# A change to a kernel

A Trainium2 kernel in raw Bass. Each change is traced through the code before it is run; then its result is given, and at the end why.

## The inputs

From the reference program:

~~~python
D_MODEL = 1024
BATCH = 1
SEQ = 1024
DEPTH = 1
CHUNK = 64
QBLOCK = 128
EPS = 1e-6
GLA_HEADS = 4
GLA_DK = 64
GLA_DV = 128
GLA_GATE_RANK = 16
GLA_GATE_NORMALIZER = 16.0
GLA_LOG_GATE_MIN = -1.0
MLA_HEADS = 8
MLA_Q_RANK = 256
MLA_KV_RANK = 128
MLA_NOPE = 64
MLA_ROPE = 32
MLA_V = 64
ROPE_BASE = 10000.0
GLA_QK_W = GLA_HEADS * GLA_DK
GLA_V_W = GLA_HEADS * GLA_DV
D_PROJ = 2 * GLA_QK_W + 2 * GLA_V_W + GLA_GATE_RANK + MLA_Q_RANK + MLA_KV_RANK + MLA_ROPE
D_MIX = GLA_V_W + MLA_HEADS * MLA_V
D_FF = 4 * D_MODEL
kernel_name = 'hymba_gla_mla_sqrelu_chunk_causal'
_drawn_inputs = setup_inputs
def setup_inputs(seed: int = 0) -> dict:
    key = jax.random.key(seed)
    ks = jax.random.split(key, 20)
    f32 = jnp.float32
    def w(k, shape, fan_in):
        return jax.random.normal(k, shape, f32) * fan_in ** -0.5
    def gain(k, shape):
        return 1.0 + 0.05 * jax.random.normal(k, shape, f32)
    x = jax.random.normal(ks[0], (BATCH, SEQ, D_MODEL), f32)
    offset = jax.random.randint(ks[1], (BATCH, 1), 0, 64, dtype=jnp.int32) * CHUNK
    positions = (offset + jnp.arange(SEQ, dtype=jnp.int32)[None, :]).astype(jnp.int32)
    return {
        'x': x,
        'positions': positions,
        'attn_norm': gain(ks[2], (DEPTH, D_MODEL)),
        'w_in': w(ks[3], (DEPTH, D_MODEL, D_PROJ), D_MODEL),
        'w_gate_up': w(ks[4], (DEPTH, GLA_GATE_RANK, GLA_QK_W), GLA_GATE_RANK),
        'b_gate': 0.1 * jax.random.normal(ks[5], (DEPTH, GLA_QK_W), f32),
        'gla_out_norm': gain(ks[6], (DEPTH, GLA_DV)),
        'q_a_norm': gain(ks[7], (DEPTH, MLA_Q_RANK)),
        'w_uq': w(ks[8], (DEPTH, MLA_Q_RANK, MLA_HEADS * (MLA_NOPE + MLA_ROPE)), MLA_Q_RANK),
        'kv_a_norm': gain(ks[9], (DEPTH, MLA_KV_RANK)),
        'w_ukv': w(ks[10], (DEPTH, MLA_KV_RANK, MLA_HEADS * (MLA_NOPE + MLA_V)), MLA_KV_RANK),
        'q_head_norm': gain(ks[11], (DEPTH, MLA_NOPE + MLA_ROPE)),
        'k_head_norm': gain(ks[12], (DEPTH, MLA_NOPE + MLA_ROPE)),
        'w_out': w(ks[13], (DEPTH, D_MIX, D_MODEL), D_MIX),
        'mlp_norm': gain(ks[14], (DEPTH, D_MODEL)),
        'w_up': w(ks[15], (DEPTH, D_MODEL, D_FF), D_MODEL),
        'w_down': w(ks[16], (DEPTH, D_FF, D_MODEL), D_FF),
    }
def setup_inputs(seed=0):
    import zlib
    import numpy as np
    out = dict(_drawn_inputs(seed))
    spreads = {}
    factors = {'b_gate': 15.71,
     'q_a_norm': 8.0,
     'kv_a_norm': 7.91,
     'q_head_norm': 8.0,
     'k_head_norm': 8.0,
     'w_gate_up': 7.217,
     'gla_out_norm': 8.0,
     'mlp_norm': 4.596}
    for name, (base, spread) in spreads.items():
        noise = np.random.default_rng([zlib.crc32(name.encode()), seed]).standard_normal(out[name].shape)
        drawn = base * np.exp(spread * noise) if base else spread * noise
        out[name] = jnp.asarray(drawn.astype(out[name].dtype))
    for name, factor in factors.items():
        out[name] = (out[name] * factor).astype(out[name].dtype)
    return out
~~~

## The kernel

This version passes the check below. Parts that the changes do not touch are left out, as marked.

~~~python
from contextlib import ExitStack
import concourse.bass as bass
from concourse import mybir
F32 = mybir.dt.float32
F32R = mybir.dt.float32r
I32 = mybir.dt.int32
ALU = mybir.AluOpType
ACT = mybir.ActivationFunctionType
AX = mybir.AxisListType
P = 128
T, D, FF = 1024, 1024, 4096
NB = T // P
KT = D // P
W = 512
# ... lines 15 to 17 left out
GH, GDK, GDV, GR = 4, 64, 128, 16
GT = GH * GDK // P
GATE_NORM, LOG_GATE_MIN = 16.0, -1.0
MH, QR, KVR, NOPE, ROPE, MV = 8, 256, 128, 64, 32, 64
DQK = NOPE + ROPE
# ... lines 23 to 40 left out
def layer(nc, x, positions, attn_norm, w_in, w_gate_up, b_gate, gla_out_norm, q_a_norm, w_uq,
# ... lines 42 to 49 left out
    with ctx:
        ctx.enter_context(nc.allow_non_contiguous_dma(reason="gains and positions of a few KB, laid by partition"))
        def sem(name):
            return ctx.enter_context(nc.semaphore(name))
        base = -(-nc.sbuf_base // 64) * 64
        KB = 1024
        def at(name, shape, offset, dt=F32):
            return nc.alloc_sbuf_tensor_at(name, shape, dt, offset=base + offset)
        A, B, X, E, RAW, GB, C = 0, 64 * KB, 128 * KB, 160 * KB, 192 * KB, 200 * KB, 204 * KB
        a_hi = at("a_hi", [P, KT, T], A, F32R)
        a_lo = at("a_lo", [P, KT, T], A + 32 * KB, F32R)
# ... lines 61 to 83 left out
        z_stage = at("z_stage", [P, 2, W], 170 * KB)
        zm = at("zm", [P, NB, ZM], 174 * KB)
        tanh_g = at("tanh_g", [P, W], 188 * KB)
        junk = at("junk", [P, QR], 190 * KB)
        gqk = at("gqk", [P, 2, DQK], GB)
        gn = at("gn", [P, GDV], GB + 768)
        wgate = at("wgate", [GR, GH * GDK], GB + 1280)
        zv = at("zv", [P, NB, W], B)
        zg = at("zg", [P, NB, W], 80 * KB)
        m_p = at("m_p", [P, 2, T], 96 * KB)
        m_v = at("m_v", [P, NB, MH * MV], 128 * KB)
        m_qT = at("m_qT", [DQK, 2, T], 144 * KB)
        m_kT = at("m_kT", [DQK, 2, T], 152 * KB)
        m_pT = at("m_pT", [P, 2, NB, P], 160 * KB)
        g_q, g_k, g_qs, g_ks, g_ke, g_qf = (at(f"g_{name}", [P, 2, GT, P], 168 * KB + 2 * KB * n)
                                            for n, name in enumerate(("q", "k", "qs", "ks", "ke", "qf")))
        sc = at("sc", [P, GH, P], 180 * KB)
# ... lines 101 to 106 stand in the diff
        xs = at("xs", [P, NB, D], X)
        act_hi = at("act_hi", [P, FT, T], E, F32R)
        act_lo = at("act_lo", [P, FT, T], E + 16 * KB, F32R)
        xn2 = at("xn2", [P, 2, D], E + 24 * KB)
        relu = at("relu", [P, 2, W], GB)
        q_d = nc.dram_tensor("q_heads", (MH, DQK, T), F32, kind="Internal").ap()
        k_d = nc.dram_tensor("k_heads", (MH, DQK, T), F32, kind="Internal").ap()
        v_d = nc.dram_tensor("v_heads", (NB, P, MH * MV), F32, kind="Internal").ap()
        z_d = nc.dram_tensor("z_gla", (2, NB, P, W), F32, kind="Internal").ap()
        place = [C]
        def small(name, shape, dt=F32):
            size = 4
            for n in shape[1:]:
                size *= n
            t = at(name, shape, place[0], dt)
            place[0] += -(-size // 32) * 32
            return t
        ident = small("ident", [P, P])
        causal = small("causal", [P, P], I32)
        cos = small("cos", [P, NB, HALF])
        sin = small("sin", [P, NB, HALF])
        pos = small("pos", [P, NB], I32)
        minus_half = small("minus_half", [P, 2 * MH])
        bg = small("bg", [P, GT])
        ga = small("ga", [P, 3])
        ssq = small("ssq", [P, 2, NB])
        rstd = small("rstd", [P, 2, NB])
        decay = small("decay", [P, GT, NB])
        g_ss = small("g_ss", [P, GH])
        g_rs = small("g_rs", [P, GH])
        c_ss = small("c_ss", [P, NB, 2])
        c_rs = small("c_rs", [P, NB, 2])
# ... lines 139 to 146 stand in the diff
            return ps[0:parts, n, :].rearrange("p (h c) -> p h c", c=P)
        x_in = [sem(f"x_in{b}") for b in range(NB)]
        raw_in = [sem(f"raw_in{s}") for s in range(RING)]
        gain_in, consts_in, phase_in, mla_w_in = sem("gain_in"), sem("consts_in"), sem("phase_in"), sem("mla_w_in")
        stored = sem("stored")
        ident_ready, pool_step, dve_step, act_step = sem("ident_ready"), sem("pool_step"), sem("dve_step"), sem("act_step")
        whi_done, wlo_done = sem("whi_done"), sem("wlo_done")
        ssq_ready, rstd_ready, xn_ready = sem("ssq_ready"), sem("rstd_ready"), sem("xn_ready")
        xT_ready, ahi_done, alo_done = sem("xT_ready"), sem("ahi_done"), sem("alo_done")
        z_ready, z_out = sem("z_ready"), sem("z_out")
        gqk_ready = sem("gqk_ready")
        rope_arg, rope_ready = sem("rope_arg"), sem("rope_ready")
        slice_free = sem("slice_free")
        qkT_ready, qkT_out, gateT_ready, gateT_out = sem("qkT_ready"), sem("qkT_out"), sem("gateT_ready"), sem("gateT_out")
        logit_ready, logit_out, softplus_ready = sem("logit_ready"), sem("logit_out"), sem("softplus_ready")
        from_mid, to_last, g_exp = sem("from_mid"), sem("to_last"), sem("g_exp")
        qs_ready, ke_ready, keT_ready, keT_out = sem("qs_ready"), sem("ke_ready"), sem("keT_ready"), sem("keT_out")
        tanh_ready, ones_ready = sem("tanh_ready"), sem("ones_ready")
        scT_ready, sc_ready, sc_zero, kv_ready, state_ready = sem("scT_ready"), sem("sc_ready"), sem("sc_zero"), sem("kv_ready"), sem("state_ready")
        o_ready, osq_ready, g_ss_ready, g_rs_ready, og_ready = sem("o_ready"), sem("osq_ready"), sem("g_ss_ready"), sem("g_rs_ready"), sem("og_ready")
        ogT_ready, g_mix_hi, g_mix_lo, cum_ready = sem("ogT_ready"), sem("g_mix_hi"), sem("g_mix_lo"), sem("cum_ready")
        qf_ready = sem("qf_ready")
        c_ss_ready, c_rs_ready, c_ready = sem("c_ss_ready"), sem("c_rs_ready"), sem("c_ready")
        cT_ready, cT_out, qkv_ready, qkv_out = sem("cT_ready"), sem("cT_out"), sem("qkv_ready"), sem("qkv_out")
        kpe_ready, sq_ready, h_ss_ready, h_rs_ready, qk_ready = sem("kpe_ready"), sem("sq_ready"), sem("h_ss_ready"), sem("h_rs_ready"), sem("qk_ready")
        headT_ready, qT_out, kT_out = sem("headT_ready"), sem("qT_out"), sem("kT_out")
        q_stored, k_stored, v_stored = sem("q_stored"), sem("k_stored"), sem("v_stored")
        z_stored = [sem(f"z_stored{n}") for n in range(2)]
# ... lines 175 to 182 stand in the diff
        block = ctx.enter_context(nc.Block())
        def raw_value(q, k):
# ... lines 185 to 200 stand in the diff
            def piece(q, k, src):
                if not (isinstance(q, int) and q == 0 and k < RING):
                    sp.wait_ge(wlo_done, KT * q + k - RING + 1)
                sp.dma_start(raw[:, k % RING, 0:src.shape[-1]], src).then_inc(raw_in[k % RING], 16)
            def in_piece(q, k):
                if q == 0:
                    piece(0, k, w_in_d[k, :, C_MLA:C_MLA + MLA_W])
                    sp.dma_start(raw[:, k % RING, MLA_W:ZM],
                                 w_in_d[k, :, C_GATE:C_GATE + GR]).then_inc(raw_in[k % RING], 16)
                else:
                    c = (C_V, C_G, C_QK)[q - 1]
# ... lines 212 to 233 stand in the diff
                        in_piece(q + 1, k)
                if q == 0:
                    sp.wait_ge(alo_done, 2 * NB)
                    sp.dma_start(m_uq[:, :, :], w_uq[0].rearrange("(k p) n -> p k n", p=P)).then_inc(mla_w_in, 16)
                    sp.dma_start(m_ukv[:, :], w_ukv[0]).then_inc(mla_w_in, 16)
# ... lines 239 to 242 left out
                        in_piece(q + 1, k)
                else:
# ... lines 245 to 263 stand in the diff
            sp.dma_start(zv[:, :, :], z_d[0].rearrange("b p n -> p b n")).then_inc(zv_in, 16)
            sp.dma_start(zg[:, :, :], z_d[1].rearrange("b p n -> p b n")).then_inc(zg_in, 16)
            for h in range(2, MH):
                head(h)
            sp.wait_ge(pv_done, len(STEPS))
            for b in range(NB):
                sp.dma_start(xs[:, b, :], x_d[b]).then_inc(x_in[b], 16)
# ... lines 271 to 282 left out
            for b in range(NB):
                sp.wait_ge(y_bank_free, 4 + 2 * NB * (FG - 1) + 2 * b + 2)
                sp.dma_start(out_d[b], xs[:, b, :]).then_inc(stored, 16)
            sp.wait_ge(stored, 16 * NB)
        @block.gpsimd
        def _(pool):
            steps = [0]
            def step(ins):
                steps[0] += 1
                ins.then_inc(pool_step, 1)
                pool.wait_ge(pool_step, steps[0])
            def rsqrt(dst, src, n, ready):
                step(pool.tensor_scalar(dst, src, 1.0 / n, EPS, ALU.mult, ALU.add))
                pool.tensor_tensor(dst, dst, minus_half[:, 0:dst.shape[-1]], ALU.pow).then_inc(ready, 1)
# ... lines 297 to 300 left out
            def low_part_at(half, count, k):
                pool.wait_ge(whi_done, count + k + 1)
                pool.tensor_tensor(w_lo[:, half, k, :], raw[:, k % RING, :],
                                   w_hi[:, half, k, :].bitcast(F32), ALU.subtract).then_inc(wlo_done, 1)
# ... lines 305 to 338 left out
            pool.dma_start(gqk[:, 0, :], q_head_norm[0].partition_broadcast(P)).then_inc(phase_in, 16)
            pool.dma_start(gqk[:, 1, :], k_head_norm[0].partition_broadcast(P)).then_inc(phase_in, 16)
            pool.dma_start(gn[:, :], gla_out_norm[0].partition_broadcast(P)).then_inc(phase_in, 16)
            pool.dma_start(wgate[:, :], w_gate_up[0]).then_inc(phase_in, 16)
# ... lines 343 to 353 stand in the diff
                    else:
                        pool.wait_ge(alo_done, 2 * NB)
# ... lines 356 to 362 stand in the diff
            for q in range(IN_GROUPS):
                for b in range(NB):
# ... lines 365 to 369 left out
            pool.wait_ge(kT_out, NB)
            pool.memset(sc[:, :, :], 0.0).then_inc(sc_zero, 1)
            pool.memset(state[:, :, :, :], 0.0).then_inc(sc_zero, 1)
            def decays(c):
                pool.wait_ge(qkT_out, c + 1)
                pool.wait_ge(g_exp, 4 * c + 3)
                pool.tensor_tensor(g_ke[:, c % 2, :, :], g_ke[:, c % 2, :, :], g_k[:, c % 2, :, :],
                                   ALU.mult).then_inc(ke_ready, 1)
                pool.wait_ge(g_exp, 4 * c + 4)
                pool.tensor_tensor(g_qf[:, c % 2, :, :], g_qf[:, c % 2, :, :], g_q[:, c % 2, :, :],
                                   ALU.mult).then_inc(qf_ready, 1)
# ... lines 381 to 384 left out
            for c in range(NB):
                if c >= 1:
                    out_rstd(c - 1)
# ... lines 388 to 393 stand in the diff
                    low_part(q, k)
            for k in range(KT):
# ... lines 396 to 401 left out
            with pool.Fori(1, FG) as g:
                for half in range(2):
                    for k in range(KT):
                        low_part_at(half, KT * (Q_UP + half) + 2 * KT * g, k)
        @block.scalar
        def _(act):
            steps = [0]
            def step(ins):
                steps[0] += 1
                ins.then_inc(act_step, 1)
                act.wait_ge(act_step, steps[0])
            def copy(dst, src, scale=1.0):
                return act.activation(dst, src, ACT.Copy, scale=scale)
            def in_high_part(q, k):
# ... lines 416 to 424 left out
                copy(wi_hi[:, n % SLICES, 0:width], raw[:, k % RING, 0:width]).then_inc(whi_done, 1)
            def high_part(q, k):
                act.wait_ge(raw_in[k % RING], raw_value(q, k))
                copy(w_hi[:, q % 2, k, :], raw[:, k % RING, :]).then_inc(whi_done, 1)
            def high_part_at(half, g, k):
                act.wait_ge(raw_in[k % RING], 16 * (2 * (Q_UP + half) + k // RING + 1) + 32 + 64 * g)
                copy(w_hi[:, half, k, :], raw[:, k % RING, :]).then_inc(whi_done, 1)
            def square_x(r, b):
                if NB * r + b:
                    act.wait_ge(ssq_ready, NB * r + b)
                act.activation(ps[:, 6:8, :].rearrange("p a n -> p (a n)"), (xs if r else x0)[:, b, :], ACT.Square,
                               accum_out=ssq[:, r, b:b + 1]).then_inc(ssq_ready, 1)
            def norm_hi(r, b):
                for j in range(2):
                    n = 2 * (NB * r + b) + j
                    act.wait_ge(xT_ready, n + 1)
                    copy(a_hi[:, 4 * j:4 * j + 4, b * P:(b + 1) * P], bank4(4 + j)).then_inc(ahi_done, 1)
# ... lines 442 to 446 left out
            def behind(s):
                if s == 1:
# ... lines 449 to 462 stand in the diff
                        if b or i:
# ... lines 464 to 470 stand in the diff
                        act.wait_ge(consts_in, 64)
                    act.wait_ge(cT_ready, b + 1)
# ... lines 473 to 483 stand in the diff
                    if b >= 1:
                        act.wait_ge(v_stored, 16 * b)
                    for i in range(2):
                        copy(qk[:, 4 * i:4 * i + 4, :], ps[:, 4 + i, 0:4 * DQK].rearrange("p (h d) -> p h d", d=DQK))
                    for i in range(2):
                        h = 4 * i
                        kv = bank4(6 + i)
                        copy(qk[:, MH + h:MH + h + 4, 0:NOPE], kv[:, :, 0:NOPE])
                        last = copy(v_stage[:, h * MV:(h + 4) * MV].rearrange("p (h d) -> p h d", d=MV), kv[:, :, NOPE:NOPE + MV])
                    last.then_inc(qkv_out, 1)
                    act.wait_ge(qkv_out, b + 1)
                    act.wait_ge(kpe_ready, b + 1)
# ... lines 496 to 503 stand in the diff
                    act.activation(g_cum[:, t, :], g_cum[:, t, :], ACT.Ln, bias=1.0).then_inc(softplus_ready, 1)
            x_square(0)
# ... lines 506 to 523 left out
            for q in range(1, IN_GROUPS):
                for b in range(NB):
                    if q == 2:
# ... lines 527 to 529 left out
                        act.activation(tanh_g[:, :], ps[:, b % 4, :], ACT.Tanh, scale=0.5).then_inc(tanh_ready, 1)
# ... lines 531 to 534 left out
            def gla_exps(c):
# ... lines 536 to 539 left out
                copy(g_k[:, c % 2, :, :], bank4(7)[:, GT:2 * GT, :]).then_inc(qkT_out, 1)
# ... lines 541 to 549 left out
            def gla_mix_hi(c):
                act.wait_ge(ogT_ready, c + 1)
                copy(a_hi[:, 0:GH, c * P:(c + 1) * P], bank4(7)).then_inc(g_mix_hi, 1)
            def gla(c, b):
                if b == 2 and c >= 1:
                    gla_mix_hi(c - 1)
                if b == 4 and c + 1 < NB:
                    act.wait_ge(keT_ready, c + 1)
                    act.wait_ge(sc_ready, 2 * c + 2)
                    copy(ke_tok[:, c, :], ps[:, 7, 2 * P:4 * P]).then_inc(keT_out, 1)
                if b == 6 and c + 1 < NB:
                    gla_exps(c + 1)
                if b == 7:
# ... lines 563 to 565 left out
                    act.activation(osq[:, :, :], bank4(7), ACT.Square).then_inc(osq_ready, 1)
            def exp(i):
                h, b = STEPS[i]
                nk = (b + 1) * P
                act.wait_ge(max_ready, i + 1)
                if i >= 2:
# ... lines 572 to 582 stand in the diff
                act.wait_ge(z_stored[n], 16 * NB)
            gla_exps(0)
            exp(0)
            for i, (h, b) in enumerate(STEPS):
                if i + 1 < len(STEPS):
                    exp(i + 1)
                act.wait_ge(pT_ready, 2 * i + 1)
                if i >= 2:
# ... lines 591 to 602 stand in the diff
                    high_part(q, k)
            act.wait_ge(z_ready, NB * (IN_GROUPS + 1))
# ... lines 605 to 616 left out
            def group(g, last):
                for j in range(2 * FT):
                    f, half = j // 2, j % 2
# ... lines 620 to 622 left out
                    act.activation(relu[:, j % 2, :], ps[:, j % 4, :], ACT.Relu).then_inc(up_bank_free, 1)
# ... lines 624 to 636 left out
        def _(dve):
            steps = [0]
            def step(ins):
                steps[0] += 1
                ins.then_inc(dve_step, 1)
                dve.wait_ge(dve_step, steps[0])
            def stt(out_, in0, scalar, in1, op0, op1):
                return dve.scalar_tensor_tensor(out=out_, in0=in0, scalar=scalar, in1=in1, op0=op0, op1=op1)
            def norm_x(r, b, src, dst):
                dve.wait_ge(rstd_ready, NB * r + b + 1)
                stt(dst, src[:, b, :], rstd[:, r, b:b + 1], gain[:, :], ALU.mult, ALU.mult).then_inc(xn_ready, 1)
            def norm_lo(r, b):
                for j in range(2):
# ... lines 650 to 652 left out
                    dve.tensor_tensor(a_lo[:, 4 * j:4 * j + 4, blk], bank4(4 + j),
                                      a_hi[:, 4 * j:4 * j + 4, blk].bitcast(F32), ALU.subtract).then_inc(alo_done, 1)
# ... lines 655 to 673 left out
            def tile_out(s):
# ... lines 675 to 684 left out
                elif q == 2:
                    dve.wait_ge(phase_in, 64)
# ... lines 687 to 689 left out
                    stt(g4, g4, 0.5, gn[:, :].unsqueeze(1).broadcast_to([P, GH, GDV]), ALU.mult, ALU.mult).then_inc(z_out, 1)
# ... lines 691 to 693 left out
            def head_norms(b):
# ... lines 695 to 708 left out
                c = cos[:, b, :].unsqueeze(1).unsqueeze(1).broadcast_to([P, 2 * MH, 2, HALF])
                s = sin[:, b, :].unsqueeze(1).unsqueeze(1).broadcast_to([P, 2 * MH, 2, HALF])
                dve.tensor_tensor(m_rc[:, :, :, :], pair, c, ALU.mult)
                step(dve.tensor_tensor(m_rs[:, :, :, :], pair, s, ALU.mult))
                dve.tensor_tensor(pair[:, :, 0, :], m_rc[:, :, 0, :], m_rs[:, :, 1, :], ALU.subtract)
                dve.tensor_tensor(pair[:, :, 1, :], m_rs[:, :, 0, :], m_rc[:, :, 1, :], ALU.add).then_inc(qk_ready, 1)
            def gate_sums(t):
                dve.wait_ge(softplus_ready, t + 1)
                if t == 0:
                    dve.wait_ge(ones_ready, 1)
                step(stt(g_log[:, t, :], g_log[:, t, :], 0.0, g_cum[:, t, :], ALU.min, ALU.subtract))
                step(dve.tensor_scalar(g_log[:, t, :], g_log[:, t, :], 1.0 / GATE_NORM, LOG_GATE_MIN, ALU.mult, ALU.max))
                for b in range(NB):
                    blk = slice(b * P, (b + 1) * P)
# ... lines 723 to 750 stand in the diff
            norm_x(0, 0, x0, x0[:, 0, :])
            norm_x(0, 1, x0, x0[:, 1, :])
# ... lines 753 to 773 left out
            def gla_decayed(c):
                dve.wait_ge(qkT_out, c + 1)
                dve.wait_ge(g_exp, 4 * c + 2)
                dve.tensor_tensor(g_qs[:, c % 2, :, :], g_qs[:, c % 2, :, :], g_q[:, c % 2, :, :], ALU.mult).then_inc(qs_ready, 1)
                dve.tensor_tensor(g_ks[:, c % 2, :, :], g_ks[:, c % 2, :, :], g_k[:, c % 2, :, :], ALU.mult).then_inc(qs_ready, 1)
            def gla_mask(c, odd):
# ... lines 780 to 784 left out
                dve.copy_predicated(sc[:, odd::2, :], causal[:, :].unsqueeze(1).broadcast_to([P, GT, P]),
                                    bank4(7)[:, 0:GT, :]).then_inc(sc_ready, 1)
            def gla_state(c):
# ... lines 788 to 792 left out
                for t in range(GT):
                    for s in range(2):
                        rows = slice(s * GDK, (s + 1) * GDK)
# ... lines 796 to 805 left out
            def gla_out(c):
# ... lines 807 to 813 left out
                dve.tensor_tensor(og[:, :, :], og[:, :, :], g4, ALU.mult).then_inc(og_ready, 1)
# ... lines 815 to 831 left out
            def row_max(i):
                h, b = STEPS[i]
                nk = (b + 1) * P
                s = ps[:, 2 * (i % 2):2 * (i % 2) + 2, :].rearrange("p a n -> p (a n)")
                dve.wait_ge(s_ready, i + 1)
                step(dve.memset(s[0:CHUNK, nk - CHUNK:nk], MASKED))
# ... lines 838 to 877 stand in the diff
            def residual(n, b):
                m = NB * (IN_GROUPS + n) + b
                dve.wait_ge(z_ready, m + 1)
                if n == 0:
                    dve.wait_ge(x_in[b], 32)
                xh = xs[:, b, n * W:(n + 1) * W]
                dve.tensor_tensor(xh, ps[:, m % 4, :], xh, ALU.add).then_inc(z_out, 1)
# ... lines 885 to 900 left out
            def group(g):
                for j in range(2 * FT):
                    f, half = j // 2, j % 2
                    cols = slice(half * W, (half + 1) * W)
                    dve.wait_ge(acthi_done, 2 * FT * g + j + 1)
                    dve.tensor_tensor(relu[:, j % 2, :], relu[:, j % 2, :], relu[:, j % 2, :],
                                      ALU.mult).then_inc(relu_ready, 1)
# ... lines 908 to 910 left out
                for t in range(2 * NB):
# ... lines 912 to 914 left out
                    dve.tensor_tensor(xh, ps[:, 4 + t % 4, :], xh, ALU.add).then_inc(y_bank_free, 1)
# ... lines 916 to 918 left out
        def _(pe):
            def mm(dst, lhsT, rhs, start, stop):
                return pe.matmul(dst, lhsT, rhs, start=start, stop=stop)
# ... lines 922 to 934 left out
            def in_project(q, b):
# ... lines 936 to 940 left out
                for k in range(KT):
# ... lines 942 to 944 left out
                    last = split_product(ps[:, n % 4, 0:width], a_hi[:, k, blk], a_lo[:, k, blk],
# ... lines 946 to 949 left out
            def project(q, b):
                n = NB * q + b
                blk = slice(b * P, (b + 1) * P)
                pe.wait_ge(z_out, n - 3)
                for k in range(KT):
                    if b == 0:
                        pe.wait_ge(wlo_done, KT * q + k + 1)
                    last = split_product(ps[:, n % 4, :], a_hi[:, k, blk], a_lo[:, k, blk],
# ... lines 958 to 991 stand in the diff
                            mm(ps[:, 4 + j, 0:4 * DQK], m_cT[:, i, :], m_uq[:, i, 4 * j * DQK:4 * (j + 1) * DQK],
                               i == 0, i == QR // P - 1)
# ... lines 994 to 1011 stand in the diff
            pe.wait_ge(ident_ready, 1)
            norm_T(0, 0, x0[:, 0, :])
# ... lines 1014 to 1029 left out
            def gla_scores(c, odd):
                rows = slice(odd * GDK, (odd + 1) * GDK)
# ... lines 1032 to 1034 left out
            def gla(c, b):
# ... lines 1036 to 1063 left out
                if b == 7:
# ... lines 1065 to 1069 left out
                    for t in range(GT):
                        mm(ps[:, 7, 2 * t * GDV:2 * (t + 1) * GDV], g_qf[:, c % 2, t, :], state[:, c % 2, t, :],
                           True, False)
                        for h in (2 * t, 2 * t + 1):
                            last = mm(bank4(7)[:, h, :], sc[:, h, :], zv[:, c, h * GDV:(h + 1) * GDV],
                                      False, h % 2 == 1)
                    last.then_inc(o_ready, 1)
            def scores(i):
                h, b = STEPS[i]
                nk = (b + 1) * P
                if i >= 2:
                    pe.wait_ge(p_ready, i - 1)
                if b == 0:
                    pe.wait_ge(head_in[h % 2], 32 * (h // 2 + 1))
                for c in range(0, nk, W):
                    n = min(W, nk - c)
                    last = mm(ps[:, 2 * (i % 2) + c // W, 0:n], m_qT[:, h % 2, b * P:(b + 1) * P],
                              m_kT[:, h % 2, c:c + n], True, True)
# ... lines 1088 to 1098 stand in the diff
                        last.then_inc(pT_ready, 1 if b >= SECOND else 2)
                if b >= SECOND:
                    last.then_inc(pT_ready, 1)
            def values(i):
                h, b = STEPS[i]
                pe.wait_ge(pT_out, i + 1)
                if b >= SECOND:
# ... lines 1106 to 1121 stand in the diff
            gla_qkT(0)
            scores(0)
            scores(1)
            for i, (h, b) in enumerate(STEPS):
                if i + 2 < len(STEPS):
                    scores(i + 2)
# ... lines 1128 to 1140 stand in the diff
                        norm_T(1, b - 2, xn2[:, b % 2, :])
            norm_T(1, NB - 2, xn2[:, NB % 2, :])
            norm_T(1, NB - 1, xn2[:, (NB - 1) % 2, :])
            def group(g, first):
                for j in range(2 * FT):
                    f, half = j // 2, j % 2
                    cols = slice(half * W, (half + 1) * W)
                    pe.wait_ge(up_bank_free, 2 * FT * g + j + 1)
                    for k in range(KT):
# ... lines 1150 to 1153 left out
                        last = split_product(ps[:, j % 4, :], wh, wl, a_hi[:, k, cols], a_lo[:, k, cols],
# ... lines 1155 to 1192 left out
~~~

## The check

Each version is built for the chip and then run in the instruction-level simulator with its race detector on. The run must end, and the outputs must be finite and agree with the reference within bounds. A version can fail by a data race, a semaphore race, a deadlock, NaN or inf, wrong values, a read of memory that it has not written, or a refusal by the build. The simulator fills memory that was never written with NaN and refuses most reads of bytes that still belong to an earlier tile. The race detector takes semaphore waits and drains, with what follows from them, as order. Queue order serves between TensorE's matmuls and transposes, except in the row-tile case below; on another engine it does not order a compute instruction's write after an earlier compute instruction's read, whatever the distance. It also counts as data races, when nothing orders them, two engines on one PSUM bank and 32-partition quadrant, reads included; two matmuls from different row tiles of one tiling mode into one bank and quadrant; and two Pool instructions in which different Q7 cores both read or both write the same 16 partitions, the cores being counted from each operand's start partition. A wait on an engine's compute instruction covers its earlier compute instructions. Most reads of SBUF or PSUM bytes last written under another tensor's name are refused, padding included.

## Change 1, to the kernel above

~~~diff
--- before.py
+++ after.py
@@ -101,6 +101,7 @@
         state = at("state", [P, 2, GT, 2 * GDV], 182 * KB)
         og = at("og", [P, GH, GDV], 186 * KB)
         osq = at("osq", [P, GH, GDV], 188 * KB)
+        om = at("om", [P, NB, 2 * MV], GB)
         ke_tok = zqk[:, :, 0:GH * GDK]
         w_hi = at("w_hi", [P, 2, KT, W], B, F32R)
         w_lo = at("w_lo", [P, 2, KT, W], B + 32 * KB, F32R)
@@ -139,8 +140,8 @@
         h_ss = small("h_ss", [P, 2 * MH])
         h_rs = small("h_rs", [P, 2 * MH])
         m_nm = small("m_nm", [P, 2])
-        m_sum = small("m_sum", [P, 2])
-        m_rden = small("m_rden", [P, 2])
+        m_sum = small("m_sum", [P, 2, NB])
+        m_rden = small("m_rden", [P, NB])
         assert base + place[0] <= nc.sbuf_usable_end
         ps = ctx.enter_context(nc.psum_tensor("ps", [P, 8, W], F32))
         def bank4(n, parts=P):
@@ -175,8 +176,9 @@
         head_in = [sem(f"head_in{n}") for n in range(2)]
         v_in = [sem(f"v_in{n}") for n in range(2)]
         zv_in, zg_in = sem("zv_in"), sem("zg_in")
-        s_ready, max_ready, p_ready, pn_ready = sem("s_ready"), sem("max_ready"), sem("p_ready"), sem("pn_ready")
+        s_ready, max_ready, p_ready, rden_ready = sem("s_ready"), sem("max_ready"), sem("p_ready"), sem("rden_ready")
         pT_ready, pT_out, pT_out2, pv_done = sem("pT_ready"), sem("pT_out"), sem("pT_out2"), sem("pv_done")
+        om_ready, omT_ready = sem("om_ready"), sem("omT_ready")
         m_mix_hi, m_mix_lo = sem("m_mix_hi"), sem("m_mix_lo")
         up_ready, up_bank_free, relu_ready = sem("up_ready"), sem("up_bank_free"), sem("relu_ready")
         acthi_done, actlo_done, y_ready, y_bank_free = sem("acthi_done"), sem("actlo_done"), sem("y_ready"), sem("y_bank_free")
@@ -185,16 +187,19 @@
             n = 2 * q + k // RING + 1
             return 16 * n + (16 * (k // RING + 1) if isinstance(q, int) and q == 0 else 32)
         Q_UP = IN_GROUPS + OUT_GROUPS
-        def prep(s, first):
-            b = (s - first) // 3
-            return b if (s - first) % 3 == 0 and 0 <= b < NB else None
+        START = [NB - 2 + 5 * b // 2 for b in range(NB)]
+        LATENTS, LATENTS_T, HEADS, HEAD_NORMS, HEADS_T = 0, 1, 2, 3, 6
+        def prep(s, stage):
+            return START.index(s - stage) if s - stage in START else None
+        GATE_T, LOGITS = NB + 1, (NB + 3, NB + 8)
         STEPS = [(h, b) for h in range(MH) for b in range(NB)]
         SECOND = NB // 2
         def seconds(i):
             return SECOND * (i // NB) + max(0, i % NB - SECOND)
-        def head_out(h, half):
-            rows = slice((h % 2) * MV, (h % 2 + 1) * MV)
-            return rows, GH + h // 2, slice(half * W, (half + 1) * W)
+        def mix_due(h, b):
+            return (h // 2 - 1, b - 1) if h % 2 == 0 and h >= 2 and b in (1, 2) else None
+        def mix_part(p, half):
+            return GH + p, slice(half * W, (half + 1) * W)
         POOL_CONSTS = 4
         @block.sync
         def _(sp):
@@ -212,22 +217,36 @@
                     piece(q, k, w_in_d[k, :, c:c + W])
             for k in range(KT):
                 in_piece(0, k)
+            def head(h):
+                if h >= 2:
+                    sp.wait_ge(s_ready, NB * (h - 1))
+                sp.dma_start(m_qT[:, h % 2, :], q_d[h]).then_inc(head_in[h % 2], 16)
+                sp.dma_start(m_kT[:, h % 2, :], k_d[h]).then_inc(head_in[h % 2], 16)
             def stores(s):
                 if NB <= s < 3 * NB:
                     n = s - NB
                     sp.wait_ge(z_out, s + 1)
                     sp.dma_start(z_d[n // NB, n % NB], z_stage[:, n % 2, :]).then_inc(z_stored[n % 2], 16)
-                b = prep(s, 8)
+                b = prep(s, HEADS)
                 if b is not None:
                     sp.wait_ge(qkv_out, b + 1)
                     sp.dma_start(v_d[b], v_stage[:, :]).then_inc(v_stored, 16)
-                b = prep(s, 10)
+                b = prep(s, HEADS_T)
                 if b is not None:
                     blk = slice(b * P, (b + 1) * P)
                     sp.wait_ge(qT_out, b + 1)
                     sp.dma_start(q_d[:, :, blk].rearrange("h d t -> d h t"), q_stage[:, :, :]).then_inc(q_stored, 16)
                     sp.wait_ge(kT_out, b + 1)
                     sp.dma_start(k_d[:, :, blk].rearrange("h d t -> d h t"), k_stage[:, :, :]).then_inc(k_stored, 16)
+                if s == START[-1] + HEADS_T:
+                    sp.wait_ge(q_stored, 16 * NB)
+                    sp.wait_ge(k_stored, 16 * NB)
+                    sp.wait_ge(v_stored, 16 * NB)
+                    head(0)
+                    for n in range(2):
+                        half = slice(n * NB // 2, (n + 1) * NB // 2)
+                        sp.dma_start(m_v[:, half, :], v_d[half].rearrange("b p n -> p b n")).then_inc(v_in[n], 16)
+                    head(1)
             for q in range(IN_GROUPS):
                 if q + 1 < IN_GROUPS:
                     for k in range(RING + 2):
@@ -245,19 +264,6 @@
                     for k in range(RING):
                         piece(IN_GROUPS, k, w_out_d[0, k])
                 stores(NB * q + NB - 1)
-            def head(h):
-                if h >= 2:
-                    sp.wait_ge(s_ready, NB * (h - 1))
-                sp.dma_start(m_qT[:, h % 2, :], q_d[h]).then_inc(head_in[h % 2], 16)
-                sp.dma_start(m_kT[:, h % 2, :], k_d[h]).then_inc(head_in[h % 2], 16)
-            sp.wait_ge(q_stored, 16 * NB)
-            sp.wait_ge(k_stored, 16 * NB)
-            sp.wait_ge(v_stored, 16 * NB)
-            head(0)
-            for n in range(2):
-                half = slice(n * NB // 2, (n + 1) * NB // 2)
-                sp.dma_start(m_v[:, half, :], v_d[half].rearrange("b p n -> p b n")).then_inc(v_in[n], 16)
-            head(1)
             sp.wait_ge(z_ready, NB * IN_GROUPS)
             for n in range(2):
                 sp.wait_ge(z_stored[n], 16 * NB)
@@ -343,11 +349,11 @@
             pool.wait_ge(phase_in, 64)
             pool.tensor_scalar(gqk[:, 0, :], gqk[:, 0, :], SCALE, None, ALU.mult).then_inc(gqk_ready, 1)
             def behind(s):
-                b = prep(s, 6)
+                b = prep(s, LATENTS)
                 if b is not None:
                     pool.wait_ge(c_ss_ready, 2 * b + 2)
                     rsqrt(c_rs[:, b, :], c_ss[:, b, :], 1.0, c_rs_ready)
-                b = prep(s, 7)
+                b = prep(s, LATENTS_T)
                 if b is not None:
                     if b >= 2:
                         pool.wait_ge(headT_ready, 2 * (b - 1))
@@ -356,7 +362,7 @@
                     pool.wait_ge(z_out, b + 1)
                     pool.tensor_copy(m_qk[:, b % 2, MH:2 * MH, NOPE:DQK],
                                      zm[:, b, QR + KVR:MLA_W].unsqueeze(1).broadcast_to([P, MH, ROPE])).then_inc(kpe_ready, 1)
-                b = prep(s, 9)
+                b = prep(s, HEAD_NORMS)
                 if b is not None:
                     pool.wait_ge(h_ss_ready, b + 1)
                     rsqrt(h_rs[:, :], h_ss[:, :], 1.0, h_rs_ready)
@@ -388,6 +394,7 @@
                 if c + 1 < NB:
                     decays(c + 1)
             out_rstd(NB - 1)
+            pool.wait_ge(omT_ready, MH)
             pool.dma_start(gain[:, :], mlp_norm[0].partition_broadcast(P)).then_inc(gain_in, 16)
             for q in range(IN_GROUPS, Q_UP):
                 for k in range(KT):
@@ -449,14 +456,14 @@
                     act.wait_ge(rope_arg, 1)
                     act.activation(sin[:, :, :], sin[:, :, :], ACT.Sin).then_inc(rope_ready, 1)
                     act.activation(cos[:, :, :], cos[:, :, :], ACT.Sin).then_inc(rope_ready, 1)
-                b = prep(s, 10)
+                b = prep(s, HEADS_T)
                 if b is not None:
                     act.wait_ge(headT_ready, 2 * b + 1)
                     if b >= 1:
                         act.wait_ge(q_stored, 16 * b)
                     copy(q_stage[:, 0:4, :], bank4(4, DQK))
                     copy(q_stage[:, 4:8, :], bank4(5, DQK)).then_inc(qT_out, 1)
-                b = prep(s, 6)
+                b = prep(s, LATENTS)
                 if b is not None:
                     act.wait_ge(z_out, b + 1)
                     for i, (c, n) in enumerate(((0, QR), (QR, KVR))):
@@ -464,7 +471,7 @@
                             act.wait_ge(c_ss_ready, 2 * b + i)
                         act.activation(junk[:, 0:n], zm[:, b, c:c + n], ACT.Square, scale=float(n) ** -0.5,
                                        accum_out=c_ss[:, b, i:i + 1]).then_inc(c_ss_ready, 1)
-                b = prep(s, 7)
+                b = prep(s, LATENTS_T)
                 if b is not None:
                     if b == 0:
                         act.wait_ge(alo_done, 2 * NB)
@@ -473,11 +480,11 @@
                     for i in range(3):
                         last = copy(m_cT[:, i, :], ps[:, 4, i * P:(i + 1) * P], ga[:, i:i + 1])
                     last.then_inc(cT_out, 1)
-                if s == 9:
+                if s == GATE_T:
                     act.wait_ge(gateT_ready, 1)
                     for i in range(2):
                         copy(zgateT[:, i * W:(i + 1) * W], ps[0:GR, 5 + i, :]).then_inc(gateT_out, 1)
-                b = prep(s, 8)
+                b = prep(s, HEADS)
                 if b is not None:
                     qk = m_qk[:, b % 2, :, :]
                     act.wait_ge(qkv_ready, b + 1)
@@ -496,8 +503,8 @@
                     if b >= 1:
                         act.wait_ge(qk_ready, b)
                     act.activation(m_sq[:, :, :], qk, ACT.Square, scale=float(DQK) ** -0.5).then_inc(sq_ready, 1)
-                if s in (13, 16):
-                    t = (s - 13) // 3
+                if s - 1 in LOGITS:
+                    t = LOGITS.index(s - 1)
                     act.wait_ge(logit_out, 2 * t + 2)
                     step(act.activation(g_cum[:, t, :], g_log[:, t, :], ACT.Abs))
                     step(act.activation(g_cum[:, t, :], g_cum[:, t, :], ACT.Exp, scale=-1.0))
@@ -572,11 +579,11 @@
                     act.wait_ge(pT_ready, 2 * (i - 1))
                 act.activation(m_p[:, i % 2, 0:nk], ps[:, 2 * (i % 2):2 * (i % 2) + 2, :].rearrange("p a n -> p (a n)")[:, 0:nk],
                                ACT.Exp, bias=m_nm[:, i % 2:i % 2 + 1],
-                               accum_out=m_sum[:, i % 2:i % 2 + 1]).then_inc(p_ready, 1)
-            def mla_mix_hi(h, half):
-                rows, k, cols = head_out(h, half)
-                act.wait_ge(pv_done, NB * h + 4 * half + 4)
-                copy(a_hi[rows, k, cols], ps[rows, 6, :]).then_inc(m_mix_hi, 1)
+                               accum_out=m_sum[:, h % 2, b:b + 1]).then_inc(p_ready, 1)
+            def mla_mix_hi(p, half):
+                k, cols = mix_part(p, half)
+                act.wait_ge(omT_ready, 2 * p + half + 1)
+                copy(a_hi[:, k, cols], ps[:, 5, :]).then_inc(m_mix_hi, 1)
             act.wait_ge(cum_ready, GT)
             act.wait_ge(v_stored, 16 * NB)
             for n in range(2):
@@ -591,12 +598,11 @@
                     act.wait_ge(pv_done, i - 1)
                 n = min(b + 1, 4)
                 copy(m_pT[:, i % 2, 0:n, :], bank4(4)[:, 0:n, :]).then_inc(pT_out, 1)
-                if b == 4:
-                    mla_mix_hi(h, 0)
-                if b == 0 and h >= 1:
-                    mla_mix_hi(h - 1, 1)
+                if mix_due(h, b):
+                    mla_mix_hi(*mix_due(h, b))
                 gla(h, b)
-            mla_mix_hi(MH - 1, 1)
+            for half in range(2):
+                mla_mix_hi(MH // 2 - 1, half)
             gla_mix_hi(NB - 1)
             for q in range(IN_GROUPS, Q_UP):
                 for k in range(KT):
@@ -723,28 +729,28 @@
                     last = dve.tensor_tensor_scan(g_cum[:, t, blk], ones[:, :], g_log[:, t, blk], 0.0, ALU.mult, ALU.add)
                 last.then_inc(cum_ready, 1)
             def behind(s):
-                b = prep(s, 10)
+                b = prep(s, HEADS_T)
                 if b is not None:
                     dve.wait_ge(headT_ready, 2 * b + 2)
                     if b >= 1:
                         dve.wait_ge(k_stored, 16 * b)
                     dve.tensor_copy(k_stage[:, 0:4, :], bank4(6, DQK))
                     dve.tensor_copy(k_stage[:, 4:8, :], bank4(7, DQK)).then_inc(kT_out, 1)
-                b = prep(s, 6)
+                b = prep(s, LATENTS)
                 if b is not None:
                     dve.wait_ge(c_rs_ready, b + 1)
                     dve.tensor_scalar(zm[:, b, 0:QR], zm[:, b, 0:QR], c_rs[:, b, 0:1], None, ALU.mult)
                     dve.tensor_scalar(zm[:, b, QR:QR + KVR], zm[:, b, QR:QR + KVR], c_rs[:, b, 1:2], None,
                                       ALU.mult).then_inc(c_ready, 1)
-                if s in (12, 15):
-                    t = (s - 12) // 3
+                if s in LOGITS:
+                    t = LOGITS.index(s)
                     for i in range(2):
                         dve.wait_ge(logit_ready, 2 * t + i + 1)
                         dve.tensor_scalar(g_log[:, t, i * W:(i + 1) * W], ps[:, 5 + i, :], bg[:, t:t + 1], None,
                                           ALU.add).then_inc(logit_out, 1)
-                if s in (14, 17):
-                    gate_sums((s - 14) // 3)
-                b = prep(s, 9)
+                if s - 2 in LOGITS:
+                    gate_sums(LOGITS.index(s - 2))
+                b = prep(s, HEAD_NORMS)
                 if b is not None:
                     head_norms(b)
             dve.wait_ge(gain_in, 16)
@@ -838,40 +844,43 @@
                 if i >= 2:
                     dve.wait_ge(p_ready, i - 1)
                 dve.tensor_reduce(m_nm[:, i % 2:i % 2 + 1], s[:, 0:nk], AX.X, ALU.max, negate=True).then_inc(max_ready, 1)
-            def normalise(i):
-                h, b = STEPS[i]
-                nk = (b + 1) * P
-                dve.wait_ge(p_ready, i + 1)
-                step(dve.reciprocal(m_rden[:, i % 2:i % 2 + 1], m_sum[:, i % 2:i % 2 + 1]))
-                dve.tensor_scalar(m_p[:, i % 2, 0:nk], m_p[:, i % 2, 0:nk], m_rden[:, i % 2:i % 2 + 1], None,
-                                  ALU.mult).then_inc(pn_ready, 1)
-            def mla_mix_lo(h, half):
-                rows, k, cols = head_out(h, half)
-                dve.wait_ge(m_mix_hi, 2 * h + half + 1)
-                dve.tensor_tensor(a_lo[rows, k, cols], ps[rows, 6, :], a_hi[rows, k, cols].bitcast(F32),
+            def head_out(h):
+                dve.wait_ge(p_ready, NB * (h + 1))
+                if h >= 1:
+                    dve.wait_ge(om_ready, h)
+                dve.reciprocal(m_rden[:, :], m_sum[:, h % 2, :]).then_inc(rden_ready, 1)
+                dve.wait_ge(rden_ready, h + 1)
+                dve.wait_ge(pv_done, NB * (h + 1))
+                if h >= 2:
+                    dve.wait_ge(omT_ready, 2 * (h // 2))
+                dve.tensor_tensor(om[:, :, (h % 2) * MV:(h % 2 + 1) * MV], ps[:, 6, :].rearrange("p (b v) -> p b v", b=NB),
+                                  m_rden[:, :].unsqueeze(2).broadcast_to([P, NB, MV]), ALU.mult).then_inc(om_ready, 1)
+            def mla_mix_lo(p, half):
+                k, cols = mix_part(p, half)
+                dve.wait_ge(m_mix_hi, 2 * p + half + 1)
+                dve.tensor_tensor(a_lo[:, k, cols], ps[:, 5, :], a_hi[:, k, cols].bitcast(F32),
                                   ALU.subtract).then_inc(m_mix_lo, 1)
             dve.wait_ge(z_stored[1], 16 * NB)
             gla_decays(0)
             gla_decayed(0)
             row_max(0)
             row_max(1)
-            normalise(0)
             for i, (h, b) in enumerate(STEPS):
                 if i + 2 < len(STEPS):
                     row_max(i + 2)
-                if i + 1 < len(STEPS):
-                    normalise(i + 1)
                 if b >= SECOND:
                     dve.wait_ge(pT_ready, 2 * i + 2)
                     if i >= 2:
                         dve.wait_ge(pv_done, i - 1)
                     dve.tensor_copy(m_pT[:, i % 2, 4:b + 1, :], bank4(5)[:, 0:b - 3, :]).then_inc(pT_out2, 1)
-                if b == SECOND:
-                    mla_mix_lo(h, 0)
                 if b == 0 and h >= 1:
-                    mla_mix_lo(h - 1, 1)
+                    head_out(h - 1)
+                if mix_due(h, b):
+                    mla_mix_lo(*mix_due(h, b))
                 gla(h, b)
-            mla_mix_lo(MH - 1, 1)
+            head_out(MH - 1)
+            for half in range(2):
+                mla_mix_lo(MH // 2 - 1, half)
             gla_sums(NB - 1)
             gla_out(NB - 1)
             gla_lo(NB - 1)
@@ -958,34 +967,37 @@
                                          w_hi[:, q % 2, k, :], w_lo[:, q % 2, k, :], k == 0, k == KT - 1)
                 last.then_inc(z_ready, 1)
             def behind(s):
-                b = prep(s, 10)
+                b = prep(s, HEADS_T)
                 if b is not None:
                     pe.wait_ge(qk_ready, b + 1)
-                    pe.wait_ge(gateT_out, 2)
-                    if s >= 12:
-                        pe.wait_ge(logit_out, 2 if s < 15 else 4)
+                    pe.wait_ge(qkv_out, min(b + 2, NB))
+                    if b in (0, 2):
+                        pe.wait_ge(logit_out, b + 2)
                     for i in range(2 * MH):
                         last = pe.transpose(bank4(4 + i // 4, DQK)[:, i % 4, :], m_qk[:, b % 2, i, :], ident[:, :])
                         if i % MH == MH - 1:
                             last.then_inc(headT_ready, 1)
-                b = prep(s, 7)
+                b = prep(s, LATENTS_T)
                 if b is not None:
                     pe.wait_ge(c_ready, b + 1)
                     if b == 0:
                         pe.wait_ge(alo_done, 2 * NB)
                     else:
                         pe.wait_ge(qkv_out, b)
-                        pe.wait_ge(qT_out, b)
+                    if b >= 2:
+                        pe.wait_ge(qT_out, b - 1)
                     for i in range(3):
                         last = pe.transpose(ps[:, 4, i * P:(i + 1) * P], zm[:, b, i * P:(i + 1) * P], ident[:, :])
                     last.then_inc(cT_ready, 1)
-                b = prep(s, 8)
+                b = prep(s, HEADS)
                 if b is not None:
                     if b == 0:
                         pe.wait_ge(mla_w_in, 32)
                         pe.wait_ge(ssq_ready, NB)
+                    elif b == 1:
+                        pe.wait_ge(gateT_out, 2)
                     else:
-                        pe.wait_ge(kT_out, b)
+                        pe.wait_ge(kT_out, b - 1)
                     pe.wait_ge(cT_out, b + 1)
                     for j in range(2):
                         for i in range(QR // P):
@@ -994,18 +1006,19 @@
                     for j in range(2):
                         last = mm(ps[:, 6 + j, :], m_cT[:, 2, :], m_ukv[:, j * W:(j + 1) * W], True, True)
                     last.then_inc(qkv_ready, 1)
-                if s == 9:
+                if s == GATE_T:
                     pe.wait_ge(z_out, NB)
                     pe.wait_ge(qkv_out, 1)
                     for b in range(NB):
                         last = pe.transpose(bank4(5 + b // 4, GR)[:, b % 4, :], zm[:, b, MLA_W:ZM], ident[:, :])
                     last.then_inc(gateT_ready, 1)
-                if s in (12, 15):
-                    t = (s - 12) // 3
-                    pe.wait_ge(qkv_out, t + 2)
-                    pe.wait_ge(qT_out, t + 1)
-                    pe.wait_ge(kT_out, t + 1)
-                    pe.wait_ge(phase_in, 64)
+                if s in LOGITS:
+                    t = LOGITS.index(s)
+                    pe.wait_ge(qkv_out, 2 * t + 2)
+                    if t == 0:
+                        pe.wait_ge(phase_in, 64)
+                    else:
+                        pe.wait_ge(kT_out, 2)
                     for i in range(2):
                         mm(ps[:, 5 + i, :], wgate[:, t * P:(t + 1) * P], zgateT[:, i * W:(i + 1) * W],
                            True, True).then_inc(logit_ready, 1)
@@ -1088,11 +1101,13 @@
                 last.then_inc(s_ready, 1)
             def p_transposes(i):
                 h, b = STEPS[i]
-                pe.wait_ge(pn_ready, i + 1)
+                pe.wait_ge(p_ready, i + 1)
                 if i >= 1:
                     pe.wait_ge(pT_out, i)
-                if seconds(i):
+                if b >= SECOND and seconds(i):
                     pe.wait_ge(pT_out2, seconds(i))
+                if b == SECOND and h >= 2:
+                    pe.wait_ge(m_mix_lo, 2 * (h // 2))
                 for c in range(b + 1):
                     last = pe.transpose(bank4(4 + c // 4)[:, c % 4, :], m_p[:, i % 2, c * P:(c + 1) * P], ident[:, :])
                     if c == min(b, 3):
@@ -1106,16 +1121,22 @@
                     pe.wait_ge(pT_out2, seconds(i) + 1)
                 if i == 0:
                     pe.wait_ge(v_in[0], 16)
-                if b == SECOND:
+                if i == SECOND:
                     pe.wait_ge(v_in[1], 16)
-                    pe.wait_ge(m_mix_lo, 2 * h + 1)
                 if b == 0 and h >= 1:
-                    pe.wait_ge(m_mix_lo, 2 * h)
-                rows, _, _ = head_out(h, 0)
-                dst = ps[rows, 6, (b % 4) * P:(b % 4 + 1) * P]
+                    pe.wait_ge(om_ready, h)
                 for c in range(b + 1):
-                    last = mm(dst, m_v[:, c, h * MV:(h + 1) * MV], m_pT[:, i % 2, c, :], c == 0, c == b)
+                    last = mm(ps[:, 6, b * MV:(b + 1) * MV], m_pT[:, i % 2, c, :], m_v[:, c, h * MV:(h + 1) * MV],
+                              c == 0, c == b)
                 last.then_inc(pv_done, 1)
+            def mix_T(p, half):
+                pe.wait_ge(om_ready, 2 * p + 2)
+                pe.wait_ge(pT_out2, seconds(2 * NB * (p + 1)))
+                if p or half:
+                    pe.wait_ge(m_mix_lo, 2 * p + half)
+                for j in range(4):
+                    last = pe.transpose(bank4(5)[:, j, :], om[:, 4 * half + j, :], ident[:, :])
+                last.then_inc(omT_ready, 1)
             pe.wait_ge(z_out, NB * IN_GROUPS)
             pe.wait_ge(qT_out, NB)
             pe.wait_ge(kT_out, NB)
@@ -1128,13 +1149,17 @@
                 p_transposes(i)
                 if i >= 1:
                     values(i - 1)
+                if mix_due(h, b):
+                    mix_T(*mix_due(h, b))
                 gla(h, b)
             values(len(STEPS) - 1)
             gla(NB, 2)
+            for half in range(2):
+                mix_T(MH // 2 - 1, half)
             for n in range(NH):
                 for b in range(NB):
                     if n == 0:
-                        pe.wait_ge(m_mix_lo, 2 * MH - 1 if b < SECOND else 2 * MH)
+                        pe.wait_ge(m_mix_lo, MH - 1 if b < NB // 2 else MH)
                         pe.wait_ge(g_mix_lo, NB)
                     project(IN_GROUPS + n, b)
                     if n == NH - 1 and b >= 2:
~~~

### Trace

1. Hunks in order.
   - Adds `om` [P, 8, 128] F32 at GB.
   - `m_sum` becomes [P, 2, NB] and `m_rden` [P, NB].
   - `pn_ready` goes; `rden_ready`, `om_ready`, `omT_ready` come.
   - `START`, stage offsets, `LOGITS`, `mix_due` and `mix_part` replace the old schedule.
   - SP: `head(0)`, `m_v` and `head(1)` loads move to s = 29.
   - Pool: stages renamed; `omT_ready >= MH` before the `gain` load.
   - ACT: accumulates into `m_sum[:, h % 2, b]`; `mla_mix_hi` reads bank 5.
   - DVE: `normalise` goes; `head_out` reads bank 6; `mla_mix_lo` reads bank 5; new tail order.
   - PE: new waits in `behind`, `p_transposes` and `values`; `values` swaps operands; `mix_T` is added, with its last calls after `gla(NB, 2)`.

2. Schedule. `START` is 6, 8, 11, 13, 16, 18, 21, 23, and the last `HEADS_T` falls at 29, below 32. First trip: HEADS b=0 at 8, GATE_T at 9 (waits `qkv_out` 1), HEADS b=1 at 10 (waits `gateT_out` 2), LOGITS t=0 at 11 (waits `qkv_out` 2), HEADS_T b=0 at 12 (waits `logit_out` 2 and `qkv_out` 2). Middle: HEADS b=3 at 15 waits `kT_out` 2, given at s=14. LOGITS t=1 at 16 waits `qkv_out` 4 and `kT_out` 2, and HEADS_T b=2 at 17 waits `logit_out` 4. Last: HEADS_T b=7 at 29 waits `qkv_out` 8, given from s=26. Every producer stands at an earlier s, and banks 4 to 7 have their readers waited for: `qT_out` b-1 in LATENTS_T guards bank 4 and, in PE order, bank 5.

3. SP move. At s = 29 SP waits for all of `q_stored`, `k_stored` and `v_stored`, the same three waits as before. The old block had no other wait of its own. The tenants of 128 to 160 KB are partly in left-out lines; the printed lines give no new overlap.

4. Does `om` destroy live bytes at GB? It fills 4096 bytes, exactly up to C; `gqk`, `gn` and `wgate` end at 2304 bytes. The first `head_out` waits `p_ready` 8, which descends from PE scores, `head_in` and the stores of all heads, hence from `qk_ready`, `z_out` and `logit_ready`. The old readers have completed. The `gain` load then waits `omT_ready` 8, and there are 4 pairs times 2 halves = 8 increments. Closed.

5. Values. `m_pT` has keys on partitions and queries along the free dimension, so as lhsT with `m_v` [keys, 64] it gives [queries, 64]. Eight groups of 64 columns make 512 fp32, one bank. Each group starts by clearing bits only, and groups are sequential, so finished columns keep their data, as the Trainium skill's PSUM page states. Dividing the rows by `m_sum` afterwards equals the former division of `m_p`. `om` column (h%2)*64+v transposes to row (h%2)*64+v of `GH + p`, the old layout.

6. Head output hazards. `values(8h)` waits `om_ready` h, so bank 6 is not overwritten during the DVE read. `m_rden` is rewritten only after `om_ready` h, and its read follows `rden_ready`. `m_sum[h % 2]` is rewritten by `exp(8h)`, which waits `max_ready` 8h+1; that `row_max` is issued after `head_out(h-2)` at step 8(h-1). `head_out(2)` waits `omT_ready` 2 before overwriting columns of `om`. The broadcast operand is SBUF with one PSUM input, legal on VectorE.

7. Does the in-loop mixing block? At (2, 0), DVE runs `head_out(1)`, waiting `pv_done` 16; PE gives it by `values(15)` in that same trip, before `values(16)` needs `om_ready` 2. At (2, 1), PE issues `mix_T(0, 0)` after `values(16)`; ACT copies on `omT_ready` 1 and DVE subtracts on `m_mix_hi` 1. At (2, 2), `mix_T(0, 1)` waits `m_mix_lo` 1, already due. At b=4, `p_transposes` waits `m_mix_lo` 2 before touching bank 5. These trips proceed.

8. The tail, per engine. PE: `values(63)`, `gla(NB, 2)`, then `mix_T(3, 0)` and `mix_T(3, 1)`. ACT: `mla_mix_hi(3, 0)` waits `omT_ready` 7, then half 1, then `gla_mix_hi(7)`. DVE: `head_out(7)`, `mla_mix_lo(3, 0)` waiting `m_mix_hi` 7, `mla_mix_lo(3, 1)` waiting 8, and only then `gla_sums(7)`, `gla_out(7)`, `gla_lo(7)`. Can `gla(NB, 2)` finish before DVE reaches `gla_out(7)`?

9. The body of PE's `gla` at b=2 is left out. Its role is still fixed by printed lines: ACT at b=2 runs `gla_mix_hi(c - 1)`, which waits `ogT_ready` c and copies bank 7. With c = 8, `gla(NB, 2)` must transpose `og` of chunk 7. That tile is finished by `dve.tensor_tensor(og[:, :, :], og[:, :, :], g4, ALU.mult).then_inc(og_ready, 1)` inside `gla_out`. The eighth `og_ready` comes only from `gla_out(NB - 1)`, so a correct transpose of chunk 7 has to wait for 8.

10. Follow the values. Six `mix_T` calls have run in the loop (h = 2, 4, 6), so `omT_ready` is 6. PE stands in `gla(NB, 2)` for `og_ready` 8, which holds 7. DVE passes `head_out(7)`, since `pv_done` reaches 64, then stands on `m_mix_hi` 7, which holds 6. ACT stands on `omT_ready` 7, whose producer lies behind PE's wait. Cycle: PE on DVE, DVE on ACT, ACT on PE. Before the change `mla_mix_hi` waited only `pv_done`, given by `values(63)` ahead of `gla(NB, 2)`, so no such loop existed.

11. Can another engine break it? Pool's `out_rstd(NB - 1)` depends on sums that DVE's `gla_sums(7)` makes, also behind the wait. Pool then waits `omT_ready` 8 and cannot supply anything.

12. Forecast: earlier accesses close, with the left-out 128 to 160 KB tenants a small residue. The tail cycle is met on every schedule, given the `og` wait that the dataflow demands. A hang is expected.

Verdict before the run: it deadlocks (chance of passing: 4 in 100).

### Result

The version failed with a data race.

~~~text
PsumBankConflict: PSUM bank conflict (core 0): PE WRITE(ps) and the earlier Activation READ(ps) both use PSUM bank 4, partitions 0-31, and nothing orders them: the earlier instruction is Activation instruction #191 and engine PE is only synchronized with Activation instructions through #190.
Prior Instruction I-1368 : ACT Activation wait:S[q_stored]>=96 out=[dt.float32@q_stage_71_set:[[1024, 96], [1, 512]]] in=[dt.float32@ps_set+2048:[[4096, 96], [1, 512]], 0, 1, 0] func=ActivationFunctionType.Copy 
Current Instruction I-4714 :  PE Matmult wait:S[qkv_out]>=8 out=[dt.float32@ps_set+2048:[[4096, 96], [1, 128]]] in=[dt.float32@ident_106_set:[[128, 128], [1, 128]], dt.float32@m_qk_64_set+1536:[[3072, 128], [1, 96]]] start_tensor_calc=True stop_tensor_calc=True is_transpose=True tile_size=(128, 128) tile_position=(0, 0) 
~~~

## Trying a fix

PE's `HEADS_T` transpose for b=7 (`qkv_out` 8) overwrites bank 4. ACT's `q_stage` copy with `q_stored` 96 reads it for b=6. Earlier blocks are covered because ACT gives `qkv_out` b+2 after its `HEADS_T` b-1. For b=7, `min(b + 2, NB)` stays 8, given at s=25, while ACT's b=6 copy stands at s=27; `LATENTS_T` b=7 waited only `qT_out` 6. Banks 6 and 7 have the same gap: `HEADS` b=7 waits `kT_out` 6, and no `HEADS` b=8 follows. The last transpose needs `qT_out` 7 and `kT_out` 7, placed where both overwrites begin. Step 10's separate tail cycle also holds: `mix_T(3, 0)` must precede `gla(NB, 2)`, since `om_ready` 8 needs only `head_out(7)`, and DVE can then reach `gla_out(7)`.

~~~diff
--- before.py
+++ after.py
@@ -972,4 +972,7 @@
                     pe.wait_ge(qk_ready, b + 1)
                     pe.wait_ge(qkv_out, min(b + 2, NB))
+                    if b == NB - 1:
+                        pe.wait_ge(qT_out, b)
+                        pe.wait_ge(kT_out, b)
                     if b in (0, 2):
                         pe.wait_ge(logit_out, b + 2)
@@ -1154,7 +1157,7 @@
                 gla(h, b)
             values(len(STEPS) - 1)
-            gla(NB, 2)
             for half in range(2):
                 mix_T(MH // 2 - 1, half)
+            gla(NB, 2)
             for n in range(NH):
                 for b in range(NB):
~~~

The two counts of 7 come from s=27, before PE's s=29, so they order both readers of banks 4 to 7 without a cycle. In the tail, `om_ready` 8 follows `pv_done` 64; both halves then pass through ACT and DVE, and DVE goes on to supply `og_ready` 8. `mix_T` uses bank 5, apart from bank 7. The earlier loads at s=29 remain a risk, because some tenants of 128 to 160 KB are left out. Chance of passing: 83 in 100.

The patched version passed the check.

The pass confirms that the two hunks together clear the check; neither ran alone, and the patched version was not run on a chip. The bank waits cure the reported race. "`mix_T(3, 0)` must precede `gla(NB, 2)`" is too strong: DVE could run `gla_sums(NB - 1)` and `gla_out(NB - 1)` before both of its last `mla_mix_lo` calls. Between the two would be too late, since `mla_mix_lo(3, 0)` already stands on `m_mix_hi` 7. That hunk rests on `gla`'s left-out body and puts the chunk 7 transposes behind the mixing handshake.

## Why change 1 failed

The deciding rule is the check's: two engines on one PSUM bank and quadrant need an order, and a wait covers nothing that the incrementing engine issued after that increment. Before the change, `qT_out` b in LATENTS_T and `kT_out` b in HEADS covered the previous item's copies, at the last item too. The Trainium skill's PSUM page makes it a chip matter as well: overlap raises `PSUM_COLLISION`, and `q_stage` could take overwritten values.

The trace in hindsight. Step 2 went wrong. It said that banks 4 to 7 "have their readers waited for" and never paired the last HEADS_T with the previous one. The printed `START`, the clamp and the stage offsets show the gap by hand. The same step placed `qkv_out` 8 "from s=26"; HEADS b=7 is at 23+2=25. Nor does every producer stand at an earlier `s`: LATENTS_T b=2 at s=12 waits `qT_out` 1, which ACT gives at s=12, and the same holds for every later b. This makes no cycle, because PE and ACT both run HEADS_T first in `behind`.

Steps 8 to 10 describe a tail cycle that lies after the race, so no run shows it. The patched version removes it by running both last `mix_T` calls before `gla(NB, 2)`, and its pass agrees with that reading without proving it. Step 12 was wrong to say that "earlier accesses close" apart from the 128 to 160 KB tenants, so its forecast of a hang missed the race at s=29.

To carry over. When a pipeline's stages are respaced and its buffer waits loosened by one trip, check the last trips separately: a wait that relied on the next item's stage, or is clamped with `min`, may cover nothing there. Of two faults, the one earlier in the run is reported first.
